# A change to a kernel

A Trainium2 kernel in Tile. Each change is traced through the code before it is run; then its result is given, and at the end why.

## The inputs

From the reference program:

~~~python
D_MODEL = 1024
BATCH = 1
SEQ = 1024
DEPTH = 1
PLE_DIM = 256
RMS_EPS = 1e-6
RET_HEADS = 8
RET_HEAD_DIM = 64
RET_WIDTH = RET_HEADS * RET_HEAD_DIM
RET_CHUNK = 128
RET_GN_EPS = 1e-5
ROPE_BASE = 10000.0
RWKV_HEADS = 8
RWKV_HEAD_DIM = 64
RWKV_WIDTH = RWKV_HEADS * RWKV_HEAD_DIM
DECAY_LORA = 64
AAA_LORA = 64
GATE_LORA = 128
RWKV_GN_EPS = 64e-5
L2_EPS = 1e-12
PEER_HEADS = 8
PEER_N_KEYS = 128
PEER_N_EXPERTS = PEER_N_KEYS * PEER_N_KEYS
PEER_QUERY_DIM = 256
PEER_HALF = PEER_QUERY_DIM // 2
PEER_TOPK = 16
PEER_TOKEN_BLOCK = 128
RET_SIZES = (RET_WIDTH, RET_WIDTH, RET_WIDTH, RET_WIDTH)
RWKV_SIZES = (RWKV_WIDTH, RWKV_WIDTH, RWKV_WIDTH, DECAY_LORA, AAA_LORA, GATE_LORA)
GATE_SIZES = (D_MODEL, D_MODEL)
RET_COLS = sum(RET_SIZES)
RWKV_COLS = sum(RWKV_SIZES)
GATE_COLS = sum(GATE_SIZES)
IN_COLS = RET_COLS + RWKV_COLS + GATE_COLS
kernel_name = 'hybrid_retention_rwkv7_peer_block'
~~~

The reference program's inputs, by name, type and shape:

~~~text
x: float32 [1, 1024, 1024]
p: float32 [1, 1, 1024, 256]
g_mix: float32 [1, 1024]
w_in: float32 [1, 1024, 5888]
ret_gn_g: float32 [1, 512]
rwkv_mu: float32 [1, 1792]
rwkv_w0: float32 [1, 512]
rwkv_w_up: float32 [1, 64, 512]
rwkv_a0: float32 [1, 512]
rwkv_a_up: float32 [1, 64, 512]
rwkv_g_up: float32 [1, 128, 512]
rwkv_k_k: float32 [1, 512]
rwkv_k_a: float32 [1, 512]
rwkv_r_k: float32 [1, 8, 64]
rwkv_gn_g: float32 [1, 512]
rwkv_gn_b: float32 [1, 512]
w_ret_br: float32 [1, 512, 1024]
w_rwkv_br: float32 [1, 512, 1024]
w_o: float32 [1, 1024, 1024]
g_ffn: float32 [1, 1024]
w_pq: float32 [1, 1024, 2048]
peer_sub_keys: float32 [1, 8, 2, 128, 128]
peer_u: float32 [1, 16384, 1024]
peer_v: float32 [1, 16384, 1024]
g_ple: float32 [1, 1024]
w_ple_gate: float32 [1, 1024, 1024]
w_ple_up: float32 [1, 256, 1024]
g_final: float32 [1024]
~~~

## The kernel

This version passes the check below. Parts that the changes do not touch are left out, as marked.

~~~python
import math
from contextlib import ExitStack
import numpy as np
import concourse.bass as bass
import concourse.tile as tile
from concourse import mybir
F32 = mybir.dt.float32
F16 = mybir.dt.float16
F32R = mybir.dt.float32r
BF16 = mybir.dt.bfloat16
I32 = mybir.dt.int32
U32 = mybir.dt.uint32
AF = mybir.ActivationFunctionType
ALU = mybir.AluOpType
AX = mybir.AxisListType
PSUM = bass.MemoryType.PSUM
P = 128
D = 1024
S = 1024
T = 256
NB = T // 128
NC = T // 64
NP = S // T
KAPPA = math.exp(-0.5)
LOWEST = -3.0e38
RET0, RWKV0, GATE0 = 0, 2048, 3840
def _blockdiag(b):
    z = np.zeros((128, 128), np.float32)
    z[:64, :64] = b
    z[64:, 64:] = b
    return z
def make_consts():
    parts, off = [], {}
    def add(name, a):
        off[name] = (sum(p.shape[1] for p in parts), a.shape[1])
        parts.append(np.ascontiguousarray(a, np.float32))
# ... lines 37 to 40 left out
    add("iota", np.tile(np.arange(128)[None], (128, 1)))
    persistent = sum(p.shape[1] for p in parts)
    gam = 1.0 - 2.0 ** (-5.0 - np.arange(8))
    add("rdec", np.repeat(gam ** 128, 64).reshape(4, 128).T)
# ... lines 45 to 48 left out
    add("scanm", np.tile((np.arange(256) % 64 != 0)[None], (128, 1)))
    def lvl(l):
        return ((t[:, None] // (2 * l) == t[None, :] // (2 * l))
                & (t[:, None] % (2 * l) >= l) & (t[None, :] % (2 * l) < l)).astype(np.float32)
    masks = sum(p.shape[1] for p in parts)
    add("causT", i[:, None] <= i[None, :])
    lt = (t[None, :] < t[:, None])
# ... lines 56 to 69 left out
    rot = cs.transpose(0, 1, 3, 2, 4).reshape(S, 4 * 256).astype(f4)
    return np.concatenate(parts, 1), off, (persistent, masks), rot
VEC = [("g_mix", 8), ("g_ffn", 8), ("g_ple", 8), ("rwkv_mu", 14), ("rwkv_w0", 4), ("rwkv_a0", 4),
       ("rwkv_k_k", 4), ("rwkv_k_a", 4), ("rwkv_r_k", 4), ("rwkv_gn_g", 4), ("rwkv_gn_b", 4)]
VOFF = {}
# ... lines 75 to 78 left out
NVEC = _o
def bcast_rows(ap, n):
    return bass.AP(tensor=ap.tensor, offset=ap.offset, ap=[[0, P], [1, n]])
class Builder:
    def __init__(self, ctx, tc, ins, out, off, npers, dbg=None):
        self.ctx, self.tc, self.nc = ctx, tc, tc.nc
        self.i, self.out, self.off, (self.npers, self.nmask) = ins, out, off, npers
        self.dbg = dbg or {}
        self.uid = 0
        self.x2 = {}
        self.work = [(u, k) for u in range(len(self.cfg["units"])) for k in range(len(self.cfg["ju"]))]
        self.kw, self.W = {}, {}
        self.um = None
        self.ph = "s"
    def nm(self, s):
        self.uid += 1
        return f"{self.ph}.{s}_{self.uid}"
    def dump(self, key, ap, dst_slice=None):
        if key in self.dbg:
            d = self.dbg[key]
            self.nc.sync.dma_start(d if dst_slice is None else dst_slice(d), ap)
    def setup(self):
        nc, tc = self.nc, self.tc
        self.q = nc.scalar if self.cfg["mq"] else nc.sync
        self.cp = self.ctx.enter_context(tc.tile_pool(name="cp", bufs=1))
        cp = self.cp
        self.cpers = cp.tile([P, self.npers], F32, name="cpers")
        self.q.dma_start(self.cpers, self.i["c_misc"][:, :self.npers])
        self.ident = self.cpers[:, 0:128]
        self.iota = self.cpers[:, 128:256]
        self.iota16 = cp.tile([P, 16], F16, name="iota16")
        nc.vector.tensor_copy(self.iota16, self.iota[:, 0:16])
        G = self.cfg["group"]
        self.iotag = cp.tile([P, 128, G], BF16, name="iotag")
        nc.vector.tensor_copy(self.iotag, self.iota[:, :, None].to_broadcast([P, 128, G]))
        self.vt = cp.tile([P, NVEC], F32, name="vt")
        self.rw_state = cp.tile([64, 4, 128], F32, name="rw_state")
        self.ret_state = cp.tile([P, 4, 128], F32, name="ret_state")
        nc.vector.memset(self.rw_state, 0.0)
        nc.vector.memset(self.ret_state, 0.0)
        self.omu = cp.tile([P, 14], F32, name="omu")
        self.zlast = cp.tile([P, 14], F32, name="zlast")
        nc.vector.memset(self.zlast, 0.0)
        self.oka = cp.tile([P, 4], F32, name="oka")
# ... lines 123 to 135 left out
    def v(self, name, k=0):
        c = VOFF[name] + k
        return self.vt[:, c:c + 1]
    def const(self, name):
        o, n = self.off[name]
        if o >= self.nmask:
            return self.cmask[:, o - self.nmask:o - self.nmask + n]
        return self.cmix[:, o - self.npers:o - self.npers + n]
    def open_mixers(self):
        nc, tc = self.nc, self.tc
        self.pctx, self.rctx = ExitStack(), ExitStack()
        self.mc = self.rctx.enter_context(tc.tile_pool(name="mc", bufs=1))
        self.wk = self.rctx.enter_context(tc.tile_pool(name="wk", bufs=2))
        self.ps = self.pctx.enter_context(tc.tile_pool(name="psmm", bufs=4, space=PSUM))
        self.pt = self.pf
# ... lines 151 to 153 left out
        self.cmix = self.mc.tile([P, self.nmask - self.npers], F32, name="cmix")
        self.q.dma_start(self.cmix, self.i["c_misc"][:, self.npers:self.nmask])
        self.cmask = self.mc.tile([P, ncols - self.nmask], BF16, name="cmask")
        for c0 in range(self.nmask, ncols, 512):
# ... lines 158 to 175 left out
        for k in range(2):
            RB1 = mc.tile([P, NC, 256], F32, name=f"RB1_{k}")
            RB2 = mc.tile([P, NC, 256], F32, name=f"RB2_{k}")
# ... lines 179 to 193 left out
    def flat(self, name):
        ap = self.i[name]
        n = 1
        for s_ in ap.shape:
            n *= s_
        return bass.AP(tensor=ap.tensor, offset=ap.offset, ap=[[1, n]])
    def mm(self):
        return self.ps.tile([P, 512], F32, tag="mm", name=self.nm("mm"), bufs=self.pb[0])
    def pr(self):
        return self.ps.tile([P, 512], F32, tag=f"pr{self.stm}", name=self.nm("pr"), bufs=self.pb[1])
    def st(self, shape, tag, dtype=F32):
        return self.wk.tile(shape, dtype, tag=f"{tag}{self.stm}", name=self.nm(tag), bufs=1)
    def pf(self):
        return self.ps.tile([P, 512], F32, tag="pf", name=self.nm("pf"), bufs=self.pb[2])
    def weights(self, src):
        nc, wp = self.nc, self.wp
        kc, n = src.shape[0] // P, src.shape[1]
        size, braw, bhi = self.wcfg
        step = min(kc, size // n)
        out = []
        for k0 in range(0, kc, step):
            raw = wp.tile([P, size], F32, tag="raw", name=self.nm("raw"), bufs=braw)
            hi = wp.tile([P, size], F32R, tag="whi", name=self.nm("whi"), bufs=bhi)
            lo = wp.tile([P, size], F32R, tag="wlo", name=self.nm("wlo"), bufs=bhi)
            rv, hv, lv = (t[:, :step * n].rearrange("p (k n) -> p k n", k=step) for t in (raw, hi, lo))
            nc.sync.dma_start(rv, src[k0 * P:(k0 + step) * P, :].rearrange("(k p) n -> p k n", p=P))
            with self.tc.high_priority():
                nc.scalar.copy(hv, rv)
                nc.vector.tensor_sub(lv, rv, hv)
            out += [(hv[:, k], lv[:, k]) for k in range(step)]
        return out
    def plain(self, src):
        kc, n = src.shape[0] // P, src.shape[1]
        size, bufs = self.wcfg[:2]
        step = min(kc, size // n)
        out = []
        for k0 in range(0, kc, step):
            raw = self.wp.tile([P, size], F32, tag="raw", name=self.nm("raw"), bufs=bufs)
            rv = raw[:, :step * n].rearrange("p (k n) -> p k n", k=step)
            self.nc.sync.dma_start(rv, src[k0 * P:(k0 + step) * P, :].rearrange("(k p) n -> p k n", p=P))
            out += [rv[:, k] for k in range(step)]
        return out
    def mm4(self, out, terms):
        for j, (l, r) in enumerate(terms):
            self.nc.tensor.matmul(out, l, r, start=(j == 0), stop=(j == len(terms) - 1))
    def mm3(self, out, terms):
        n = len(terms)
        for j, (lh, ll, rh, rl) in enumerate(terms):
            self.nc.tensor.matmul(out, lh, rh, start=(j == 0), stop=False)
            self.nc.tensor.matmul(out, lh, rl, start=False, stop=False)
            self.nc.tensor.matmul(out, ll, rh, start=False, stop=(j == n - 1))
    def rstd(self, x, eps=1e-6, n=D):
        nc, pool = self.nc, self.npool
        junk = pool.tile([P, D], BF16, tag="stage", name=self.nm("junk"), bufs=3 if pool is self.h1 else 1)
        st = pool.tile([P, 2], F32, tag="st", name=self.nm("st"), bufs=4)
        nc.scalar.activation(junk, x, AF.Square, accum_out=st[:, 0:1])
        nc.vector.tensor_scalar(st[:, 0:1], st[:, 0:1], 1.0 / n, eps, op0=ALU.mult, op1=ALU.add)
        self.rsqrt(st[:, 1:2], st[:, 0:1], pool=pool)
        return st[:, 1:2]
    def rsqrt(self, y, x, wide=None, pool=None):
        V = self.nc.vector
        n = x.shape[-1]
        t = pool.tile([P, n], F32, tag=f"rsq{n}", name=self.nm("rsq"), bufs=2) if pool else self.st([P, n], f"rsq{n}")
        V.tensor_scalar(y.bitcast(I32), x.bitcast(I32), -0.5, 1597463007.0, op0=ALU.mult, op1=ALU.add)
        for step in range(3):
            V.tensor_mul(t, x, y)
            V.scalar_tensor_tensor(t, t, -0.5, y, op0=ALU.mult, op1=ALU.mult)
            if wide is None or step < 2:
                V.scalar_tensor_tensor(y, t, 1.5, y, op0=ALU.add, op1=ALU.mult)
            else:
                sh = list(wide.shape)
                V.scalar_tensor_tensor(wide, t[:, :, None].to_broadcast(sh), 1.5, y[:, :, None].to_broadcast(sh),
                                       op0=ALU.add, op1=ALU.mult)
    def to_T(self, xs, gname, hi, lo):
        nc = self.nc
        for kc in range(8):
            pt = self.mm()[:, :T]
            for tb in range(NB):
                nc.tensor.transpose(pt[:, tb * 128:(tb + 1) * 128], xs[tb][:, kc * 128:(kc + 1) * 128], self.ident)
            g = self.v(gname, kc)
            nc.scalar.activation(hi[:, kc, :], pt, AF.Copy, scale=g)
            nc.vector.scalar_tensor_tensor(lo[:, kc, :], pt, g, hi[:, kc, :], op0=ALU.mult, op1=ALU.subtract)
    def project(self, t0, n):
        self.ph = f"P{t0}"
        nc, h1 = self.nc, self.h1
        self.t0, self.n = t0, n
        self.chunk = n if n <= 512 else n // 2
        hT = [h1.tile([P, 8, n], F32R, tag=f"hT{k}", name=self.nm("hT")) for k in range(2)]
        self.rgn = h1.tile([P, 512], F32, tag="rgn", name=self.nm("rgn"))
        self.q.dma_start(self.rgn, bcast_rows(self.flat("ret_gn_g"), 512))
        self.lora = h1.tile([P, 512], F32, tag="lora", name=self.nm("lora"))
        self.q.dma_start(self.lora[0:64], self.i["rwkv_w_up"][0])
        self.q.dma_start(self.lora[64:128], self.i["rwkv_a_up"][0])
        self.gup = h1.tile([P, 512], F32, tag="gup", name=self.nm("gup"))
        self.q.dma_start(self.gup, self.i["rwkv_g_up"][0])
        for b2 in range(n // T):
            xs = []
            for tb in range(NB):
                self.stm = tb
                x = self.st([P, D], "FQ")
                r0 = t0 + b2 * T + tb * 128
                self.q.dma_start(x, self.i["x"][0, r0:r0 + 128, :])
                r = self.rstd(x)
                nc.vector.tensor_scalar(x, x, r, None, op0=ALU.mult)
                xs.append(x)
            self.to_T(xs, "g_mix", *(h[:, :, b2 * T:b2 * T + T] for h in hT))
        self.hT = hT
    def columns(self, w):
        for c0 in range(0, self.n, self.chunk):
            tt = slice(c0, c0 + self.chunk)
            pz = self.mm()[:, :self.chunk]
            self.mm3(pz, [(*w[kc], self.hT[0][:, kc, tt], self.hT[1][:, kc, tt]) for kc in range(8)])
            yield slice(self.t0 + c0, self.t0 + c0 + self.chunk), pz
    def stage(self, bufs=3):
        return self.h1.tile([P, 512], F32, tag="stage", name=self.nm("stage"), bufs=bufs)
    RWKV_CTS = (12, 13, 0, 4, 8, 1, 5, 9, 2, 6, 10, 3, 7, 11)
    def project_rwkv(self, cts=RWKV_CTS):
        nc, n = self.nc, self.chunk
        w_in = self.i["w_in"][0]
        for ct in cts:
            self.ph = f"Pw{self.t0}"
            w = self.weights(w_in[:, RWKV0 + ct * 128:RWKV0 + ct * 128 + 128])
            mu, omu, last = self.v("rwkv_mu", ct), self.omu[:, ct:ct + 1], self.zlast[:, ct:ct + 1]
            for tt, pz in self.columns(w):
                tmp, z = self.stage()[:, :n], self.stage()[:, :n]
                nc.scalar.activation(tmp, pz, AF.Copy, scale=omu)
                nc.vector.scalar_tensor_tensor(z[:, 1:n], pz[:, 0:n - 1], mu, tmp[:, 1:n], op0=ALU.mult, op1=ALU.add)
                nc.vector.scalar_tensor_tensor(z[:, 0:1], last, mu, tmp[:, 0:1], op0=ALU.mult, op1=ALU.add)
                if tt.stop < S:
                    nc.scalar.copy(last, pz[:, n - 1:n])
                if ct < 12:
                    self.q.dma_start(self.zsd[ct // 4, ct % 4, :, tt], z)
                elif ct == 12:
                    nc.scalar.activation(z[0:64], z[0:64], AF.Tanh)
                    for p in range(4):
                        cols = slice(p * 128, p * 128 + 128)
                        for j, bias in enumerate(("rwkv_w0", "rwkv_a0")):
                            r = slice(j * 64, j * 64 + 64)
                            pw = self.mm()[:, :n]
                            nc.tensor.matmul(pw, self.lora[r, cols], z[r], start=True, stop=True)
                            o = self.stage()[:, :n]
                            nc.scalar.activation(o, pw, AF.Sigmoid, bias=self.v(bias, p))
                            self.q.dma_start(self.zsd[3 + j, p, :, tt], o)
                else:
                    nc.scalar.activation(z, z, AF.Sigmoid)
                    for p in range(4):
                        pg = self.mm()[:, :n]
                        nc.tensor.matmul(pg, self.gup[:, p * 128:p * 128 + 128], z, start=True, stop=True)
                        o = self.stage()[:, :n]
                        nc.scalar.copy(o, pg)
                        self.q.dma_start(self.zsd[5, p, :, tt], o)
    def project_gates(self, cts):
        self.ph = f"Pg{self.t0}"
        nc = self.nc
        w_in = self.i["w_in"][0]
        for ct in cts:
            w = self.weights(w_in[:, GATE0 + ct * 128:GATE0 + ct * 128 + 128])
            for tt, pz in self.columns(w):
                o = self.stage()[:, :self.chunk]
                nc.scalar.activation(o, pz, AF.Sigmoid)
                self.q.dma_start(self.gd[ct % 8, :, ct // 8, tt], o)
    def project_ret(self, cts):
        self.ph = f"Pr{self.t0}"
        nc, wk, hT = self.nc, self.wk, self.hT
        w_in = self.i["w_in"][0]
        for ct in cts:
            w = self.weights(w_in[:, ct * 256:ct * 256 + 256])
            cs = slice(ct * 256, ct * 256 + 256)
            for tb in range(self.n // 128):
                pz = self.mm()[:, :256]
                tt = slice(tb * 128, tb * 128 + 128)
                rows = slice(self.t0 + tb * 128, self.t0 + tb * 128 + 128)
                self.mm3(pz, [(hT[0][:, kc, tt], hT[1][:, kc, tt], *w[kc]) for kc in range(8)])
                o = self.stage()[:, :256]
                if ct < 4:
                    rt = self.h1.tile([P, 2, 128], F32, tag="rot", name=self.nm("rot"), bufs=2)
                    self.q.dma_start(rt, self.i["c_rot"][rows, cs].rearrange("p (a b) -> p a b", a=2))
                    cos = rt[:, 0].rearrange("p (h d) -> p h d", h=4)
                    sin = rt[:, 1].rearrange("p (h d) -> p h d", h=4)
                    z = pz.rearrange("p (h a d) -> p h a d", h=4, a=2)
                    dst = o.rearrange("p (h a d) -> p h a d", h=4, a=2)
                    t2 = self.stage()[:, :256].rearrange("p (h a d) -> p h a d", h=4, a=2)
                    nc.vector.tensor_mul(dst, z, cos[:, :, None, :].to_broadcast([P, 4, 2, 32]))
                    nc.vector.tensor_mul(t2, z, sin[:, :, None, :].to_broadcast([P, 4, 2, 32]))
                    nc.vector.tensor_sub(dst[:, :, 0], dst[:, :, 0], t2[:, :, 1])
                    nc.vector.tensor_add(dst[:, :, 1], dst[:, :, 1], t2[:, :, 0])
                elif ct < 6:
                    nc.scalar.copy(o, pz)
                else:
                    nc.scalar.activation(o, pz, AF.Sigmoid)
                    nc.vector.tensor_mul(o, pz, o)
                    nc.vector.tensor_mul(o, o, self.rgn[:, (ct - 6) * 256:(ct - 6) * 256 + 256])
                self.q.dma_start(self.retd[rows, cs], o)
    def retention(self, hf):
        self.ph = f"T{hf}"
        nc = self.nc
        R = self.ret_state
        for tb in range(NB):
            self.stm = 0
            glob = hf * NB + tb
            rows = slice(glob * 128, glob * 128 + 128)
            zqk = self.st([P, 2, 512], "FQ")
            zq, zk = zqk[:, 0], zqk[:, 1]
            zv = self.st([P, NC + 1, 2, 64], "ST").rearrange("p a b c -> p (a b c)")[:, :512]
            self.q.dma_start(zqk, self.retd[rows, 0:1024].rearrange("p (a b) -> p a b", a=2))
            self.q.dma_start(zv, self.retd[rows, 1024:1536])
            qT = self.st([P, 4, 128], "M")
            kT = self.st([P, 4, 128], "MT")
            for src, dst in ((zq, qT), (zk, kT)):
                pt = self.pr()
# ... lines 404 to 407 left out
            for e in range(2):
                pt = self.pr()
                for p in range(4):
                    nc.tensor.matmul(pt[:, p * 128:(p + 1) * 128], kT[e * 64:e * 64 + 64, p, :],
                                     qT[e * 64:e * 64 + 64, p, :], start=True, stop=True)
                s = self.st([P, 4, 128], ("LT", "X")[e])
                nc.vector.tensor_mul(s, pt.rearrange("p (a b) -> p a b", a=4),
# ... lines 415 to 457 left out
    def rwkv(self, hf):
        for p in range(4):
            self.rwkv_pair(hf, p)
    def rwkv_pair(self, hf, p):
        self.ph = f"R{hf}{p}"
# ... lines 463 to 465 left out
        V = nc.vector
        tt = slice(hf * T, hf * T + T)
        def wT(tag):
            return self.st([P, T], tag)
        def c3(ap):
            return ap.rearrange("p (c t) -> p c t", c=NC)
        def load(j, tag):
            t = wT(tag)
            self.q.dma_start(t, self.zsd[j, p, :, tt])
            return t
        zr, zk, zv, cs, a = (load(j, t) for j, t in enumerate(("zr", "zkk", "zvv", "cs", "aa")))
        V.tensor_tensor_scan(cs, self.const("scanm"), cs, 0.0, op0=ALU.mult, op1=ALU.add)
        E = self.st([P, NC, 65], "E")
# ... lines 479 to 504 left out
        ST = self.st([P, NC + 1, 2, 64], "ST")
# ... lines 506 to 514 left out
        PC = self.st([64, 2, NC], "PC")
        nc.scalar.copy(PC.rearrange("p h c -> p (h c)"), pc[0:64, :2 * NC])
        FQ = self.rwkv_group(self.opsets[p % 2])
# ... lines 518 to 530 left out
        Y = wT("t1")
# ... lines 532 to 548 left out
        for tb in range(NB):
            nc.tensor.matmul(pn[:, tb * 2:tb * 2 + 2], sq[:, tb * 128:tb * 128 + 128], self.const("hsel"),
                             start=True, stop=True)
        st = self.st([P, 2, 2 * NB], "hst")
# ... lines 553 to 556 left out
        for tb in range(NB):
# ... lines 558 to 561 left out
    def rwkv_group(self, ops):
        nc = self.nc
        RB1, RB2 = ops
        V = nc.vector
        def g4(tag):
            return self.st([P, NC, 128], tag)
        def bc(m, n):
            return m[:, None, :].to_broadcast([P, n, 128])
        def j4(t):
            return t.rearrange("p (j n) -> p j n", j=NC)
        M, LT, AM, BN = g4("M"), g4("LT"), g4("AM"), g4("BN")
# ... lines 573 to 586 left out
        for l in (2, 4, 8, 16, 32):
            X = g4("X")
# ... lines 589 to 591 left out
            MT = g4("MT")
# ... lines 593 to 601 left out
        pz = self.pr()
        for j in range(NC):
            nc.tensor.matmul(pz[:, j * 128:j * 128 + 128], M[:, j], BN[:, j], start=True, stop=True)
        Z = BN
        nc.scalar.copy(Z.rearrange("p j n -> p (j n)"), pz)
        FQ = self.st([P, 2, NC, 128], "FQ")
# ... lines 608 to 616 left out
    def branches(self, u):
        self.ph = f"M{u}"
        nc, big = self.nc, self.big
        t0, n = self.cfg["mf"][u]
        yT = big.tile([P, 8, n], F32, tag="yT", name=self.nm("yT"))
        self.q.dma_start(yT, self.yd[:, :, t0:t0 + n])
        mT = big.tile([P, 8, n], F32, tag="mT", name=self.nm("mT"))
        wr, ww = self.i["w_ret_br"][0], self.i["w_rwkv_br"][0]
        for dt in range(8):
            dc = slice(dt * 128, dt * 128 + 128)
            sg = big.tile([P, 2, n], F32, tag="sg", name=self.nm("sg"), bufs=2)
# ... lines 628 to 635 left out
    def w_out(self, u, mT):
        self.ph = f"O{u}"
        nc, big = self.nc, self.big
        t0, n = self.cfg["mf"][u]
        wo = self.i["w_o"][0]
        xs = []
        for tb in range(n // 128):
            x = big.tile([P, D], F32, tag=f"x1_{tb}", name=self.nm("x1"))
# ... lines 644 to 653 left out
        for tb in range(n // 128):
            self.dump("x1", xs[tb], lambda d: d[t0 + tb * 128:t0 + tb * 128 + 128, :])
        return xs
    def norm2(self, u, xs):
        self.ph = f"N{u}"
        nc, big = self.nc, self.big
        V = nc.vector
        t0, n = self.cfg["mf"][u]
        hT = [big.tile([P, 8, n], F32R, tag=tag, name=self.nm("h2T")) for tag in ("yT", "mT")]
        for tb in range(n // 128):
# ... lines 664 to 666 left out
            h2 = big.tile([P, D], F32, tag="row", name=self.nm("h2"))
# ... lines 668 to 671 left out
        for kc in range(8):
            pt = self.mm()[:, :n]
            for tb in range(n // 128):
                nc.tensor.transpose(pt[:, tb * 128:(tb + 1) * 128], xs[tb][:, kc * 128:(kc + 1) * 128], self.ident)
            g = self.v("g_ffn", kc)
            nc.scalar.activation(hT[0][:, kc, :], pt, AF.Copy, scale=g)
            V.scalar_tensor_tensor(hT[1][:, kc, :], pt, g, hT[0][:, kc, :], op0=ALU.mult, op1=ALU.subtract)
        return hT
    def queries(self, u, hT):
        self.ph = f"F{u}"
        nc, big = self.nc, self.big
        t0, n = self.cfg["mf"][u]
        w_pq = self.i["w_pq"][0]
        for h in range(8):
            sk = big.tile([P, 2, 128], F32, tag="sk", name=self.nm("sk"), bufs=2)
            self.q.dma_start(sk, self.skd[:, 2 * h:2 * h + 2, :])
            qs = []
            for c in range(2):
                g = 2 * h + c
                w = self.weights(w_pq[:, g * 128:g * 128 + 128])
                pq = self.mm()[:, :n]
                self.mm3(pq, [(*w[kc], hT[0][:, kc], hT[1][:, kc]) for kc in range(8)])
                qT = big.tile([P, n], F32, tag="qT", name=self.nm("qT"), bufs=3 if n <= T else 2)
                nc.scalar.copy(qT, pq)
                qs.append(qT)
            for b in range(0, n // 128, 2):
                pS = self.pf().rearrange("p (t c n) -> p t c n", t=2, c=2)
                for tb in range(2):
                    for c in range(2):
                        nc.tensor.matmul(pS[:, tb, c, :], qs[c][:, (b + tb) * 128:(b + tb) * 128 + 128], sk[:, c, :],
                                         start=True, stop=True)
                sc = big.tile([P, 2, 2, 128], F32, tag="sc", name=self.nm("sc"), bufs=2)
                nc.scalar.copy(sc, pS)
                b0 = t0 // 128 + b
                self.q.dma_start(self.scd[b0:b0 + 2, :, h].rearrange("b p c n -> p b c n"), sc)
    def choose(self, b):
        self.ph = f"S{b}"
        tv = self.sel.tile([P, 8, 2, 16], F32, tag="tv", name=self.nm("tv"), bufs=1)
        ti = self.sel.tile([P, 8, 2, 16], U32, tag="ti", name=self.nm("ti"), bufs=1)
        for h in range(0, 8, 2):
            sc = self.sel.tile([P, 2, 2, 128], F32, tag="oh", name=self.nm("sc"), bufs=2)
            self.q.dma_start(sc, self.scd[b, :, h:h + 2])
            for k in range(2):
                for c in range(2):
                    self.top16(tv[:, h + k, c, :], ti[:, h + k, c, :], sc[:, k, c, :])
        self.select(b, tv, ti)
    def top16(self, v, i, s):
        V = self.nc.vector
        V.max(v[:, 0:8], s)
        V.max_index(i[:, 0:8], v[:, 0:8], s)
        V.match_replace(s, v[:, 0:8], s, LOWEST)
        V.max(v[:, 8:16], s)
        V.max_index(i[:, 8:16], v[:, 8:16], s)
    BOXES = [(0, 1, 16), (1, 3, 8), (4, 4, 4), (8, 8, 1)]
    cfg = dict(nv=5, parts=((0, 256), (256, 768)), mq=0, vq=1, wp1=(512, 4, 4), mf=((0, 256), (256, 256), (512, 512)), wp2=(512, 5, 3), nu=3,
               group=16, nab=2, aact=(1, 4), lp=1, nmore=2, nx=3, lb=2, early=(0, 1, 2, 6), tail=(3, 4, 5, 7), nk=4, late=0, units=((0, 384), (384, 384)), ju=((0, 32), (32, 32), (64, 32), (96, 32)),
               order="[0 x0 r T0 g ] { M0 O0 N0 F0 } [1 x1 S0 S1 r T1 R2 D0 T2 R3 T3 g D1 ] "
                     "{ M1 O1 N1 F1 ( M2 S2 O2 } < N2 S3 F2 D2 W ) ",
               later=("W1 D3 S4 D4 S5 D5", "S6 G6 S7 G7"))
    def select(self, b, tv, ti):
        self.ph = f"S{b}"
        nc, wk = self.nc, self.sel
        V = nc.vector
        def t(tag, dt, shape=(8, 16)):
            return wk.tile([P, *shape], dt, tag=tag, name=self.nm(tag), bufs=2 if tag == "oh" else 1)
        cand = t("oh", F32, (8, 64))
# ... lines 738 to 744 left out
        V.tensor_copy(tih, ti)
        bv, bp = t("bv", F32), t("bp", I32)
        for h in range(8):
            self.top16(bv[:, h, :], bp[:, h, :].bitcast(U32), cand[:, h, :])
        m, n = t("m", I32), t("n", I32)
        rank = t("rank", F16, (2, 8, 16))
        V.tensor_scalar(m, bp, 3, None, op0=ALU.logical_shift_right)
        V.tensor_scalar(n, bp, 2, None, op0=ALU.logical_shift_right)
        V.scalar_tensor_tensor(m, n, -5.0, m, op0=ALU.add, op1=ALU.max)
        V.scalar_tensor_tensor(m, bp, -47.0, m, op0=ALU.add, op1=ALU.max)
        V.tensor_scalar(rank[:, 0], m, -1.0, 0.0, op0=ALU.add, op1=ALU.max)
        V.tensor_scalar(m, bp, 16.0, -8.0, op0=ALU.is_ge, op1=ALU.mult)
        V.tensor_scalar(n, bp, 40.0, -4.0, op0=ALU.is_ge, op1=ALU.mult)
        V.tensor_add(m, m, n)
        V.tensor_scalar(n, bp, 56.0, -3.0, op0=ALU.is_ge, op1=ALU.mult)
        V.scalar_tensor_tensor(m, n, 15.0, m, op0=ALU.add, op1=ALU.add)
        V.tensor_tensor(m, bp, m, op=ALU.bitwise_and)
        V.tensor_copy(rank[:, 1], m)
        ijf = t("ijf", F32, (2, 8, 16))
        sh = [P, 4, 16, 16]
        i16 = self.iota16[:, None, None, :].to_broadcast(sh)
        for c in range(2):
            for hh in (slice(0, 4), slice(4, 8)):
                oh = t("oh", F32, (8, 64)).rearrange("p a b -> p (a b)").bitcast(F16)
                oh = oh.rearrange("p (h k n) -> p h k n", h=4, k=16)
# ... lines 770 to 783 left out
        pt = self.pt()[:, :256]
# ... lines 785 to 794 left out
    def open_dots(self, n):
        up = ExitStack()
        self.up = up.enter_context(self.tc.tile_pool(name=self.nm("up"), bufs=1, side="right"))
        self.nu = n
        return up
    def dots(self, b, direct=False):
        self.ph = f"D{b}"
        nc, up = self.nc, self.up
        V = nc.vector
        rows = slice(b * 128, b * 128 + 128)
        def t128(tag, dt=F32, bufs=1):
            return up.tile([P, 128], dt, tag=tag, name=self.nm(tag), bufs=bufs)
# ... lines 807 to 809 left out
        h2 = up.tile([P, D], F32, tag="u_h2", name=self.nm("u_h2"), bufs=1)
# ... lines 811 to 833 left out
    def row(self, k):
        more = self.cfg["nmore"] if self.um else 0
        if k % (self.nu + more) < self.nu:
            return self.up.tile([P, D], F32, tag="u", name=self.nm("u"), bufs=self.nu)
        return self.um.tile([P, D], F32, tag="u", name=self.nm("u"), bufs=more)
    def direct(self):
        b, ids, t = self.gather
        self.ph = f"G{b}"
        nc, up = self.nc, self.up
        V = nc.vector
        rows = slice(b * 128, b * 128 + 128)
        table = self.i["peer_v"][0]
        x = up.tile([P, D], F32, tag="u_h2", name=self.nm("u_x"), bufs=1)
# ... lines 847 to 857 left out
    def open_values(self):
        vc = ExitStack()
        e = vc.enter_context
        self.wl.append(e(self.tc.tile_pool(name="wl1", bufs=1)))
        self.vp = e(self.tc.tile_pool(name="vp", bufs=2))
        if self.cfg["nmore"]:
            self.um = e(self.tc.tile_pool(name="um", bufs=1))
        self.pacc = e(self.tc.tile_pool(name="pacc", bufs=6, space=PSUM))
        pw = e(self.tc.tile_pool(name="pw", bufs=2, space=PSUM))
        self.pt = self.pw = lambda: pw.tile([P, 512], F32, tag="pw", name=self.nm("pw"))
        return vc
    def open_first(self):
        wc = ExitStack()
        self.wl = [wc.enter_context(self.tc.tile_pool(name="wl0", bufs=1, side="right"))]
        self.wb = wc.enter_context(self.tc.tile_pool(name="wb", bufs=2, side="right"))
        def pw():
            self.stm = 1 - self.stm
            return self.pr()
        self.pw = pw
        return wc
    def keys(self, b):
        self.ph = f"K{b}"
        nc, wb = self.nc, self.wb
        V = nc.vector
        rows = slice(b * 128, b * 128 + 128)
        ijf = wb.tile([P, 2, 128], F32, tag="ijf", name=self.nm("ijf"), bufs=1)
        self.q.dma_start(ijf, self.ijd[:, :, rows])
        ij = wb.tile([P, 2, 128], BF16, tag="ij", name=self.nm("ij"), bufs=self.cfg["nk"])
        V.tensor_copy(ij, ijf)
        neg = wb.tile([P, 128], F32, tag="neg", name=self.nm("neg"), bufs=self.cfg["nk"])
        nc.scalar.activation(neg, ijf[:, 0], AF.Copy, scale=-1.0)
        w3 = wb.tile([P, 3, 128], BF16, tag="w3", name=self.nm("w3"), bufs=self.cfg["nk"])
        w = wb.tile([P, 128], F32, tag="w", name=self.nm("w"), bufs=1)
        self.q.dma_start(w, self.wd[rows, :])
        pt = self.pw()
        nc.tensor.transpose(pt[:, :128], w, self.ident)
        rest = wb.tile([P, 128], F32, tag="rest", name=self.nm("rest"), bufs=1)
# ... lines 895 to 900 left out
    def build(self, i):
        u, k = self.work[i]
        self.ph = f"W{u}"
        nc, wb = self.nc, self.wb
        V = nc.vector
        t0, n = self.cfg["units"][u]
        j0, nj = self.cfg["ju"][k]
        W = self.wl[i % 2].tile([P, nj, n], F32, tag="W", name=self.nm("W"))
        G = self.cfg["group"]
        for g0 in range(0, n, G):
            A = wb.tile([P, 128 * G], BF16, tag="A", name=self.nm("A"), bufs=self.cfg["nab"])
            B = wb.tile([P, 3, nj, G], BF16, tag="B", name=self.nm("B"), bufs=self.cfg["nab"])
            one = wb.tile([P, nj, G], BF16, tag="one", name=self.nm("one"))
            pw = self.pw()
            b = (t0 + g0) // 128
            if b not in self.kw:
                self.kw[b] = self.keys(b)
                self.ph = f"W{u}"
            ij, w3, neg = self.kw[b]
            tt = slice(g0 % 128, g0 % 128 + G)
            if (g0 // G) % self.cfg["aact"][1] >= self.cfg["aact"][0]:
                At = A.rearrange("p (i t) -> p t i", t=G)
                V.tensor_tensor(A.rearrange("p (i t) -> p i t", t=G), self.iotag,
                                ij[:, None, 0, tt].to_broadcast([P, 128, G]), op=ALU.is_equal)
            else:
                At = A.rearrange("p (t i) -> p t i", t=G)
                for t in range(G):
                    nc.scalar.activation(At[:, t], self.iota, AF.Square, bias=neg[:, tt.start + t:tt.start + t + 1])
                nc.scalar.activation(A, A, AF.Relu, scale=-1.0, bias=1.0)
            V.tensor_tensor(one, self.iotag[:, j0:j0 + nj],
                            ij[:, None, 1, tt].to_broadcast([P, nj, G]), op=ALU.is_equal)
            V.tensor_mul(B, one[:, None].to_broadcast([P, 3, nj, G]),
                         w3[:, :, None, tt].to_broadcast([P, 3, nj, G]))
            for t in range(G):
                for k in range(3):
                    nc.tensor.matmul(pw[:, t * nj:t * nj + nj], At[:, t], B[:, k, :, t], start=(k == 0), stop=(k == 2))
            nc.scalar.copy(W[:, :, g0:g0 + G].rearrange("p j t -> p t j"), pw[:, :G * nj].rearrange("p (t j) -> p t j", t=G))
        return W
    def stream(self, u, k, W, acc):
        self.ph = f"V{u}"
        nc, vp = self.nc, self.vp
        table = self.i["peer_v"][0].rearrange("(a b) d -> a b d", b=128)
        j0, nj = self.cfg["ju"][k]
        for jj in range(nj):
            j = j0 + jj
            v = vp.tile([P, D], F32, tag="v", name=self.nm("v"), bufs=self.cfg["nv"])
            nc.sync.dma_start(v, table[:, j, :])
            for tb in range(len(acc)):
                for h in range(2):
                    nc.tensor.matmul(acc[tb][h], W[:, jj, tb * 128:tb * 128 + 128], v[:, h * 512:h * 512 + 512],
                                     start=(j == 0), stop=(j == 127))
    def later(self, steps):
        for step in steps.split():
            if step[0] == "S":
                self.choose(int(step[1:]))
            elif step[0] == "W":
                self.W[int(step[1:])] = self.build(int(step[1:]))
            else:
                self.dots(int(step[1:]), step[0] == "G")
    def values(self):
        V, nc, vp = self.nc.vector, self.nc, self.vp
        self.q = nc.scalar if self.cfg["vq"] else nc.sync
        units, nk, work, W = self.cfg["units"], len(self.cfg["ju"]), self.work, self.W
        for i, (u, k) in enumerate(work):
            if i == len(work) - 1:
                self.first.close()
                self.open_tail()
                self.direct()
            if k == 0:
                self.later(self.cfg["later"][u])
                acc = [[self.pacc.tile([P, 512], F32, tag="acc", name=self.nm("acc")) for _ in range(2)]
                       for _ in range(units[u][1] // 128)]
            self.stream(u, k, W.pop(i), acc)
            if i == len(work) - 1:
                for b in self.cfg["early"]:
                    with self.tc.high_priority() if self.cfg["lp"] else ExitStack():
                        self.tail(b, True)
            if k == nk - 1:
                self.add_up(u, acc)
            if i + 2 < len(work) and (k < nk - 1 or not self.cfg["late"]):
                W[i + 2] = self.build(i + 2)
    def add_up(self, u, acc):
        self.ph = f"V{u}"
        nc, vp = self.nc, self.vp
        t0, n = self.cfg["units"][u]
        for tb in range(n // 128):
            rows = slice(t0 + tb * 128, t0 + tb * 128 + 128)
            x = vp.tile([P, D], F32, tag="x", name=self.nm("x"), bufs=self.cfg["nx"])
            self.q.dma_start(x, self.x1d[rows, :])
            with self.tc.high_priority():
                for h in range(2):
                    cols = slice(h * 512, h * 512 + 512)
                    nc.vector.tensor_add(x[:, cols], x[:, cols], acc[tb][h])
                self.q.dma_start(self.x2d[rows, :], x)
            self.dump("x2", x, lambda d: d[rows, :])
    def open_tail(self):
        self.npool = self.tk = self.up_ctx.enter_context(self.tc.tile_pool(name="tk", bufs=2, side="right"))
        self.ph = "L"
        self.wt = self.tk.tile([P, 10, D], F32, tag="wt", name="wt", bufs=1)
        for src, k0, n in ((self.i["w_ple_up"][0], 8, 2), (self.i["w_ple_gate"][0], 0, 8)):
            self.q.dma_start(self.wt[:, k0:k0 + n], src.rearrange("(k p) n -> p k n", p=P))
        self.gfin = self.tk.tile([P, D], F32, tag="gfin", name="gfin", bufs=1)
        self.q.dma_start(self.gfin, bcast_rows(self.flat("g_final"), D))
    def tail(self, b, early=False):
        self.ph = f"L{b}"
        nc, tk = self.nc, self.tk
        V = nc.vector
        rows = slice(b * 128, b * 128 + 128)
        def t(tag, n, bufs=self.cfg["lb"]):
            return tk.tile([P, n], F32, tag=tag, name=self.nm(tag), bufs=bufs)
# ... lines 1011 to 1013 left out
        pt = self.pw()[:, :256]
        for kc in range(2):
            nc.tensor.transpose(pt[:, kc * 128:kc * 128 + 128], pp[:, kc * 128:kc * 128 + 128], self.ident)
        nc.scalar.copy(pT, pt.rearrange("p (k n) -> p k n", k=2))
        if b in self.x2:
            x = self.x2[b]
        else:
            x = t("x2", D)
            self.q.dma_start(x, self.x2d[rows, :])
        hT = t("hT", D).rearrange("p (k n) -> p k n", k=8)
        for half in range(2):
            pt = self.pw()
            for j in range(4):
                kc = half * 4 + j
                nc.tensor.transpose(pt[:, j * 128:j * 128 + 128], x[:, kc * 128:kc * 128 + 128], self.ident)
                nc.scalar.activation(hT[:, kc], pt[:, j * 128:j * 128 + 128], AF.Copy, scale=self.v("g_ple", kc))
        r = self.rstd(x)
        for h in range(2):
            cs = slice(h * 512, h * 512 + 512)
            po = self.pw() if early else self.pacc.tile([P, 512], F32, tag="acc", name=self.nm("po"))
            self.mm4(po, [(hT[:, kc], self.wt[:, kc, cs]) for kc in range(8)])
            sg = t("sg", 512)
            nc.scalar.activation(sg, po, AF.Sigmoid, scale=r)
            pu = self.pw() if early else self.pacc.tile([P, 512], F32, tag="acc", name=self.nm("pu"))
            self.mm4(pu, [(pT[:, kc], self.wt[:, 8 + kc, cs]) for kc in range(2)])
            V.tensor_mul(sg, sg, pu)
            V.tensor_add(x[:, cs], x[:, cs], sg)
        r = self.rstd(x)
        o = t("o", D)
        V.scalar_tensor_tensor(o, x, r, self.gfin, op0=ALU.mult, op1=ALU.mult)
        self.q.dma_start(self.out[0, rows, :], o)
    def open_weights(self, ctx, name, size, raw, hi, side="left"):
        self.wcfg = (size, raw, hi)
        self.wp = ctx.enter_context(self.tc.tile_pool(name=name, bufs=2, side=side))
    def open_part(self):
        h1 = ExitStack()
        self.npool = self.h1 = h1.enter_context(self.tc.tile_pool(name=self.nm("h1"), bufs=1, side="right"))
        self.open_weights(h1, self.nm("wp1"), *self.cfg["wp1"], "right")
        return h1
    def open_big(self, side="right"):
        bg = ExitStack()
        self.npool = self.big = bg.enter_context(self.tc.tile_pool(name=self.nm("big"), bufs=1, side=side))
        return bg
    def mixers(self):
        up = self.open_dots(self.cfg["nu"])
        self.sel = up.enter_context(self.tc.tile_pool(name="sel", bufs=1, side="right"))
        self.open_mixers()
        mT, xs, h2T = {}, {}, {}
        for step in self.cfg["order"].split():
            op, k = step[0], int(step[1:] or 0)
            if op == "[":
                pools = self.open_part()
                self.project(*self.cfg["parts"][k])
            elif op == "{":
                pools = ExitStack()
                self.open_weights(pools, self.nm("wp2"), *self.cfg["wp2"], "right")
                pools.push(self.open_big())
            elif op == "(":
                self.rctx.close()
                last = ExitStack()
                self.open_weights(last, self.nm("wp2"), *self.cfg["wp2"])
                last.push(self.open_big("left"))
            elif op == "<":
                self.first = self.open_first()
            elif op == ")":
                last.close()
            elif op == "W":
                self.W[0] = self.build(0)
            elif op in "]}":
                pools.close()
            elif op == "w":
                self.project_rwkv()
            elif op == "x":
                for p in range(4):
                    self.project_rwkv(self.RWKV_CTS[3 * p + (2 if p else 0):3 * p + 5])
                    self.rwkv_pair(k, p)
            elif op == "r":
                self.project_ret(range(8))
            elif op == "g":
                self.project_gates(range(16))
            elif op == "R":
                self.rwkv(k)
            elif op == "Q":
                self.rwkv_pair(k // 10, k % 10)
            elif op == "T":
                self.retention(k)
            elif op == "M":
                mT[k] = self.branches(k)
            elif op == "O":
                xs[k] = self.w_out(k, mT[k])
            elif op == "N":
                h2T[k] = self.norm2(k, xs[k])
            elif op == "F":
                self.queries(k, h2T[k])
            elif op == "S":
                self.choose(k)
            else:
                self.dots(k)
        self.pctx.close()
        self.up_ctx = up
        return up
    def run(self):
        self.setup()
        up = self.mixers()
        vc = self.open_values()
        self.values()
        for b in self.cfg["tail"]:
            self.tail(b)
        vc.close()
        up.close()
_INS = ["x", "p", "g_mix", "w_in", "ret_gn_g", "rwkv_mu", "rwkv_w0", "rwkv_w_up", "rwkv_a0", "rwkv_a_up", "rwkv_g_up",
        "rwkv_k_k", "rwkv_k_a", "rwkv_r_k", "rwkv_gn_g", "rwkv_gn_b", "w_ret_br", "w_rwkv_br", "w_o", "g_ffn", "w_pq",
        "peer_sub_keys", "peer_u", "peer_v", "g_ple", "w_ple_gate", "w_ple_up", "g_final"]
def kernel(**inputs):
# ... lines 1128 to 1130 left out
    cmisc, off, npers, rot = make_consts()
# ... lines 1132 to 1134 left out
    for name, a in given.items():
        arrays[f"in_{name}_dram"] = a
        ins[name] = nc.dram_tensor(f"in_{name}_dram", a.shape, mybir.dt.from_np(a.dtype), kind="ExternalInput").ap()
    out = nc.dram_tensor("out_0_dram", (1, S, D), F32, kind="ExternalOutput").ap()
# ... lines 1139 to 1144 left out
~~~

## The check

Each version is built for the chip and then run in the instruction-level simulator with its race detector on. The run must end, and the outputs must be finite and agree with the reference within bounds. A version can fail by a data race, a semaphore race, a deadlock, NaN or inf, wrong values, a read of memory that it has not written, or a refusal by the build. The simulator fills memory that was never written with NaN and refuses most reads of bytes that still belong to an earlier tile. Tile gives a tile its slot at its first write; tiles of one tag take their slots in the order in which the code first writes them, while other ready work may be reordered; a deadlock over slots is found when the kernel is built.

## Change 1, to the kernel above

~~~diff
--- before.py
+++ after.py
@@ -88,7 +88,7 @@
         self.x2 = {}
         self.work = [(u, k) for u in range(len(self.cfg["units"])) for k in range(len(self.cfg["ju"]))]
         self.kw, self.W = {}, {}
-        self.um = None
+        self.um, self.hT = None, {}
         self.ph = "s"
     def nm(self, s):
         self.uid += 1
@@ -242,9 +242,12 @@
             self.nc.tensor.matmul(out, lh, rh, start=(j == 0), stop=False)
             self.nc.tensor.matmul(out, lh, rl, start=False, stop=False)
             self.nc.tensor.matmul(out, ll, rh, start=False, stop=(j == n - 1))
-    def rstd(self, x, eps=1e-6, n=D):
-        nc, pool = self.nc, self.npool
-        junk = pool.tile([P, D], BF16, tag="stage", name=self.nm("junk"), bufs=3 if pool is self.h1 else 1)
+    def rstd(self, x, eps=1e-6, n=D, stream=False):
+        nc, pool = self.nc, self.cp if stream else self.npool
+        if stream:
+            junk = self.st([P, NC, 128], "MT").rearrange("p a b -> p (a b)").bitcast(BF16)
+        else:
+            junk = pool.tile([P, D], BF16, tag="stage", name=self.nm("junk"), bufs=1)
         st = pool.tile([P, 2], F32, tag="st", name=self.nm("st"), bufs=4)
         nc.scalar.activation(junk, x, AF.Square, accum_out=st[:, 0:1])
         nc.vector.tensor_scalar(st[:, 0:1], st[:, 0:1], 1.0 / n, eps, op0=ALU.mult, op1=ALU.add)
@@ -266,19 +269,19 @@
                                        op0=ALU.add, op1=ALU.mult)
     def to_T(self, xs, gname, hi, lo):
         nc = self.nc
+        n = len(xs) * 128
         for kc in range(8):
-            pt = self.mm()[:, :T]
-            for tb in range(NB):
+            pt = self.mm()[:, :n]
+            for tb in range(len(xs)):
                 nc.tensor.transpose(pt[:, tb * 128:(tb + 1) * 128], xs[tb][:, kc * 128:(kc + 1) * 128], self.ident)
             g = self.v(gname, kc)
             nc.scalar.activation(hi[:, kc, :], pt, AF.Copy, scale=g)
             nc.vector.scalar_tensor_tensor(lo[:, kc, :], pt, g, hi[:, kc, :], op0=ALU.mult, op1=ALU.subtract)
     def project(self, t0, n):
         self.ph = f"P{t0}"
-        nc, h1 = self.nc, self.h1
+        h1 = self.h1
         self.t0, self.n = t0, n
         self.chunk = n if n <= 512 else n // 2
-        hT = [h1.tile([P, 8, n], F32R, tag=f"hT{k}", name=self.nm("hT")) for k in range(2)]
         self.rgn = h1.tile([P, 512], F32, tag="rgn", name=self.nm("rgn"))
         self.q.dma_start(self.rgn, bcast_rows(self.flat("ret_gn_g"), 512))
         self.lora = h1.tile([P, 512], F32, tag="lora", name=self.nm("lora"))
@@ -286,23 +289,30 @@
         self.q.dma_start(self.lora[64:128], self.i["rwkv_a_up"][0])
         self.gup = h1.tile([P, 512], F32, tag="gup", name=self.nm("gup"))
         self.q.dma_start(self.gup, self.i["rwkv_g_up"][0])
-        for b2 in range(n // T):
+        for c0 in range(t0, t0 + n, self.chunk):
+            if c0 not in self.hT:
+                self.normed(c0, self.chunk, h1)
+    def normed(self, c0, n, pool):
+        self.ph = f"H{c0}"
+        hT = [pool.tile([P, 8, n], F32R, tag=f"hT{k}", name=self.nm("hT")) for k in range(2)]
+        for b0 in range(0, n, T):
+            m = min(T, n - b0)
             xs = []
-            for tb in range(NB):
+            for tb in range(m // 128):
                 self.stm = tb
                 x = self.st([P, D], "FQ")
-                r0 = t0 + b2 * T + tb * 128
+                r0 = c0 + b0 + tb * 128
                 self.q.dma_start(x, self.i["x"][0, r0:r0 + 128, :])
-                r = self.rstd(x)
-                nc.vector.tensor_scalar(x, x, r, None, op0=ALU.mult)
+                r = self.rstd(x, stream=True)
+                self.nc.vector.tensor_scalar(x, x, r, None, op0=ALU.mult)
                 xs.append(x)
-            self.to_T(xs, "g_mix", *(h[:, :, b2 * T:b2 * T + T] for h in hT))
-        self.hT = hT
+            self.to_T(xs, "g_mix", *(h[:, :, b0:b0 + m] for h in hT))
+        self.hT[c0] = hT
     def columns(self, w):
         for c0 in range(0, self.n, self.chunk):
-            tt = slice(c0, c0 + self.chunk)
+            hT = self.hT[self.t0 + c0]
             pz = self.mm()[:, :self.chunk]
-            self.mm3(pz, [(*w[kc], self.hT[0][:, kc, tt], self.hT[1][:, kc, tt]) for kc in range(8)])
+            self.mm3(pz, [(*w[kc], hT[0][:, kc], hT[1][:, kc]) for kc in range(8)])
             yield slice(self.t0 + c0, self.t0 + c0 + self.chunk), pz
     def stage(self, bufs=3):
         return self.h1.tile([P, 512], F32, tag="stage", name=self.nm("stage"), bufs=bufs)
@@ -354,14 +364,15 @@
                 self.q.dma_start(self.gd[ct % 8, :, ct // 8, tt], o)
     def project_ret(self, cts):
         self.ph = f"Pr{self.t0}"
-        nc, wk, hT = self.nc, self.wk, self.hT
+        nc = self.nc
         w_in = self.i["w_in"][0]
         for ct in cts:
             w = self.weights(w_in[:, ct * 256:ct * 256 + 256])
             cs = slice(ct * 256, ct * 256 + 256)
             for tb in range(self.n // 128):
                 pz = self.mm()[:, :256]
-                tt = slice(tb * 128, tb * 128 + 128)
+                c0 = tb * 128 // self.chunk * self.chunk
+                hT, tt = self.hT[self.t0 + c0], slice(tb * 128 - c0, tb * 128 - c0 + 128)
                 rows = slice(self.t0 + tb * 128, self.t0 + tb * 128 + 128)
                 self.mm3(pz, [(hT[0][:, kc, tt], hT[1][:, kc, tt], *w[kc]) for kc in range(8)])
                 o = self.stage()[:, :256]
@@ -723,8 +734,8 @@
         V.max(v[:, 8:16], s)
         V.max_index(i[:, 8:16], v[:, 8:16], s)
     BOXES = [(0, 1, 16), (1, 3, 8), (4, 4, 4), (8, 8, 1)]
-    cfg = dict(nv=5, parts=((0, 256), (256, 768)), mq=0, vq=1, wp1=(512, 4, 4), mf=((0, 256), (256, 256), (512, 512)), wp2=(512, 5, 3), nu=3,
-               group=16, nab=2, aact=(1, 4), lp=1, nmore=2, nx=3, lb=2, early=(0, 1, 2, 6), tail=(3, 4, 5, 7), nk=4, late=0, units=((0, 384), (384, 384)), ju=((0, 32), (32, 32), (64, 32), (96, 32)),
+    cfg = dict(nv=7, parts=((0, 256), (256, 768)), mq=0, vq=1, wp1=(512, 4, 4), mf=((0, 256), (256, 256), (512, 512)), wp2=(512, 5, 3), nu=3,
+               group=16, nab=2, aact=(1, 4), lp=1, nmore=1, nx=2, bp=(), lb=2, early=(0, 1, 2, 6), tail=(3, 4, 5, 7), nk=4, late=0, units=((0, 384), (384, 384)), ju=((0, 32), (32, 32), (64, 32), (96, 32)),
                order="[0 x0 r T0 g ] { M0 O0 N0 F0 } [1 x1 S0 S1 r T1 R2 D0 T2 R3 T3 g D1 ] "
                      "{ M1 O1 N1 F1 ( M2 S2 O2 } < N2 S3 F2 D2 W ) ",
                later=("W1 D3 S4 D4 S5 D5", "S6 G6 S7 G7"))
@@ -978,7 +989,8 @@
             if k == nk - 1:
                 self.add_up(u, acc)
             if i + 2 < len(work) and (k < nk - 1 or not self.cfg["late"]):
-                W[i + 2] = self.build(i + 2)
+                with self.tc.high_priority() if i in self.cfg["bp"] else ExitStack():
+                    W[i + 2] = self.build(i + 2)
     def add_up(self, u, acc):
         self.ph = f"V{u}"
         nc, vp = self.nc, self.vp
@@ -1064,6 +1076,9 @@
             if op == "[":
                 pools = self.open_part()
                 self.project(*self.cfg["parts"][k])
+            elif op == "+":
+                self.pre = self.rctx.enter_context(self.tc.tile_pool(name="pre", bufs=1))
+                self.normed(self.cfg["parts"][1][0], self.cfg["parts"][1][1] // 2, self.pre)
             elif op == "{":
                 pools = ExitStack()
                 self.open_weights(pools, self.nm("wp2"), *self.cfg["wp2"], "right")
~~~

### Trace

1. The diff, hunk by hunk.
 - `__init__`: `self.hT` becomes a dict.
 - `rstd`: gains `stream`. With it, scratch comes from wk tag `MT{stm}` and the statistics from pool `cp` (tags `st`, `rsq1`). Without it, junk is tag `stage`, `bufs=1`.
 - `to_T`: width follows `len(xs)`.
 - `project`: the single `[P, 8, n]` pair is gone; a loop over chunks calls `normed(c0, self.chunk, h1)`.
 - `normed` (new): allocates `hT0`, `hT1` as `[P, 8, n]` F32R per chunk and stores the pair under `self.hT[c0]`.
 - `columns` and `project_ret`: look the pair up by chunk start.
 - `cfg`: `nv` 5 to 7, `nmore` 2 to 1, `nx` 3 to 2, new `bp=()`; `order` and `parts` unchanged.
 - `values`: optional `high_priority` around `build`.
 - `mixers`: a new step `+` that would normalise the first chunk of part 1 into a pool `pre`.

2. `rstd` with `stream`. Does the junk view match x? `self.st([P, NC, 128], "MT")` has NC = 256/64 = 4, so 512 fp32 or 2048 bytes. The bitcast to BF16 gives 1024 columns, equal to `x` of `[P, D]`. The tag `MT0`/`MT1` has the same 2 KiB shape in `retention` (`[P, 4, 128]`) and in `g4("MT")`. Each call writes the scratch before anything could read it, and nothing reads it. Statistics: `st[:, 0:1]` is written by `accum_out` before the `tensor_scalar` reads it, and `rsqrt` writes `y` before using it. The operands are SBUF only and legal for ScalarE and VectorE. This part closes on these lines.

3. Non-stream calls. Printed callers without `stream` are the ones in `tail`; those in `norm2` are partly left out, so nothing is guessed there. The old expression gave 3 buffers only when the pool was `h1`, and 1 otherwise. Those pools keep 1, so no change of slots follows.

4. `to_T` widths. Part 1 has n = 768, so `chunk = n // 2 = 384`. `normed(256, 384, h1)` runs b0 = 0 with m = 256 (two rows, r0 = 256 and 384), then b0 = 256 with m = 128 (one row, r0 = 512). For the last, `pt` is 128 wide, one transpose is issued, and the outputs are `h[:, :, 256:384]`. `normed(640, 384, h1)` loads rows 640, 768, then 896. Every column of each tile is covered. The indices are right.

5. Lookup keys. In part 0, n = 256 and chunk = 256, so the key is 0; `columns` asks `self.hT[0 + 0]`. In part 1 the keys are 256 and 640; `columns` asks 256 + 0 and 256 + 384 = 640. In `project_ret`, tb = 0 gives c0 = 0 and tt 0:128; tb = 2 gives c0 = 256 // 384 * 384 = 0 and tt 256:384; tb = 3 gives 384 // 384 * 384 = 384, key 640 and tt 0:128; tb = 5 gives key 640 and tt 256:384. Names and slices agree with what `normed` writes.

6. Slots of `hT0` and `hT1`. How many does `h1` give? `open_part` says `tile_pool(name=self.nm("h1"), bufs=1, side="right")`, and `pool.tile([P, 8, n], F32R, tag=f"hT{k}", ...)` passes no `bufs`. Each tag therefore has one slot. In part 0 there is one trip, so one tile per tag. In part 1 the loop `for c0 in range(t0, t0 + n, self.chunk)` makes two trips, at 256 and 640, and both test `c0 not in self.hT`. Is key 256 already present? Only `+` would put it there with pool `pre`, and the `order` string reads `"[0 x0 r T0 g ] { M0 O0 N0 F0 } [1 x1 ...`, with no `+`. Hence both chunks allocate in `h1` under the same one-slot tags.

7. Is that survivable by waiting? The first write of the 640 pair (the `nc.scalar.activation(hi[:, kc, :], ...)` at kc = 0) needs the slot of the 256 pair, which is released only after all accessors of the 256 pair. Those accessors are every chunk-0 matmul of part 1: `x1` (14 column tiles), `r` (8) and finally `g` (16). So the 640 pair could be written only after the chunk-0 matmul of the last gate tile.

8. Can the chunk-0 matmuls all run first? Take `project_rwkv` with cts 12, 13, 0. `wp1=(512, 4, 4)` gives size 512 and `bhi = 4`. For n = 128, `step = min(8, 512 // 128) = 4`, so one `weights` call takes two `whi` tiles. Cts 12 and 13 fill all four slots. Ct 0's first `whi` tile needs ct 12's first tile released. Ct 12's weights are read in both trips of `columns`: trip 0 with the 256 pair, trip 1 with `self.hT[640]`. Trip 1 waits for the 640 pair to be written.

9. The chain closes on itself: ct 0's weights wait for ct 12's trip-1 matmuls; those wait for the writes of the 640 pair; those wait for release of the 256 pair; that release waits for ct 0's trip-0 matmuls (and all later ones), which wait for ct 0's weights. Reordering ready work does not break it, because every link is a data dependency or a slot wait. Engine choice and priority do not matter either. The previous single 768-wide tile had no such second allocation.

10. Remaining places. In `row`, `k % (3 + 1) < 3` sends one of four rows to `um`, which has one buffer; consistent. Space: the `vp` tiles named `v` and `x` go from 5 + 3 to 7 + 2 of 4 KiB, plus 4 KiB, and `um` gives 4 KiB back; `h1` loses 24 KiB of the old 48 KiB, since each pair is 2 × 8 × 384 × 4 bytes = 24 KiB. `cp` grows by the small `st` and `rsq1` tiles only. The full total cannot be formed from the printed lines. `bp=()` makes `i in self.cfg["bp"]` always false, so `build` is ordered as before.

11. Could something fail before the cycle? No out-of-range index, missing key or illegal operand was found in steps 2 to 5, and no printed space growth is large. The slot cycle of step 9 is certain on every schedule and appears while the build orders part 1, before any simulation. The forecast is a deadlock over the one slot of `hT0`/`hT1`, found at build.

Verdict before the run: it deadlocks (chance of passing: 3 in 100).

### Result

The version deadlocked.

~~~text
DeadlockException: Deadlock detected!
Tile R12.E_1434_6446 (needed by I-6447, InstMemset from kernel.py::490) is waiting for a slot of tag 'E0' of pool 'wk' (bufs=1); all of that tag's slots are held by R10.E_1214_5430.
Tile R13.E_1544_6954 (needed by I-6955, InstMemset from kernel.py::490) is waiting for a slot of tag 'E1' of pool 'wk' (bufs=1); all of that tag's slots are held by R11.E_1324_5938.
Tile Pw256.whi_1174_5195 (needed by I-5198, InstTensorCopy from kernel.py::221) is waiting for a slot of tag 'whi' of pool 'F0.wp1_1037' (bufs=4); all of that tag's slots are held by Pw256.whi_1102_4925, Pw256.whi_1105_4931, Pw256.whi_1146_5080, Pw256.whi_1149_5086.
Tile Pw256.raw_1197_5344 (needed by I-5347, InstDMACopy from kernel.py::219) is waiting for a slot of tag 'raw' of pool 'F0.wp1_1037' (bufs=4); all of that tag's slots are held by Pw256.raw_1173_5194, Pw256.raw_1176_5200, Pw256.raw_1185_5269, Pw256.raw_1188_5275.
Tile Pr256.rot_1681_7744 (needed by I-7745, InstDMACopy from kernel.py::381) is waiting for a slot of tag 'rot' of pool 'F0.h1_1036' (bufs=2); all of that tag's slots are held by Pr256.rot_1673_7676, Pr256.rot_1677_7710.
Tile H640.FQ_1089_4874 (needed by I-4875, InstDMACopy from kernel.py::305) is waiting for a slot of tag 'FQ0' of pool 'wk' (bufs=1); all of that tag's slots are held by H640.FQ_1073_4798.
Tile H640.mm_1083_4844 (needed by I-4845, InstMatmult from kernel.py::276) is waiting for a slot of tag 'mm' of pool 'psmm' (bufs=2); all of that tag's slots are held by H640.mm_1081_4834, H640.mm_1082_4839.
Tile H640.hT_1071_4796 (needed by I-4837, InstActivation from kernel.py::278) is waiting for a slot of tag 'hT0' of pool 'F0.h1_1036' (bufs=1); all of that tag's slots are held by H256.hT_1041_4668.
If the tiles on a line above must be live at the same time, raise bufs= for their tag or give some of them another tag.
  line 1154, in kernel: with tile.TileContext(nc) as tc:
~~~

## Trying a fix

Steps 6 to 9 found this: H640.hT_1071 waits for 'hT0' (bufs=1), held by H256.hT_1041, while Pw256.whi_1174 waits on four held 'whi' slots. The repair must let both part-1 pairs live together: one slot per chunk that `project` itself normalises.

~~~diff
--- before.py
+++ after.py
@@ -290,10 +290,10 @@
         self.gup = h1.tile([P, 512], F32, tag="gup", name=self.nm("gup"))
         self.q.dma_start(self.gup, self.i["rwkv_g_up"][0])
-        for c0 in range(t0, t0 + n, self.chunk):
-            if c0 not in self.hT:
-                self.normed(c0, self.chunk, h1)
-    def normed(self, c0, n, pool):
+        todo = [c0 for c0 in range(t0, t0 + n, self.chunk) if c0 not in self.hT]
+        for c0 in todo:
+            self.normed(c0, self.chunk, h1, len(todo))
+    def normed(self, c0, n, pool, bufs=1):
         self.ph = f"H{c0}"
-        hT = [pool.tile([P, 8, n], F32R, tag=f"hT{k}", name=self.nm("hT")) for k in range(2)]
+        hT = [pool.tile([P, 8, n], F32R, tag=f"hT{k}", name=self.nm("hT"), bufs=bufs) for k in range(2)]
         for b0 in range(0, n, T):
             m = min(T, n - b0)
~~~

Part 1 gets two slots per tag, so the 640 pair is written without waiting for the last gate matmul. Two pairs of 24 KiB equal the 48 KiB of the passing kernel's 768-wide pair; part 0 keeps one slot. The `vp` and `um` changes cancel in total. The remaining risks are the few bytes added to `cp`, whose full space total cannot be recounted, and a second slot fault in the rearranged buffers; both look small. Chance of passing: 91 in 100.

The patched version passed the check.

The pass confirms that one slot per chunk cures the deadlock, and that the two-slot version fits the memory; it was not run on a chip. The patch keeps the per-chunk tiles and adds no order. It gives up the 24 KiB that `h1` would have saved in part 1. With no `+` in `order`, the run did not exercise that step, so a `todo` of one chunk in part 1 is unproven.

## Why change 1 failed

A one-slot tag admits a later tile only when the earlier one is released, and a tile is released only after all its accessors, reads and writes. The one slot comes from the pool's `bufs=1`, and the message names the tile that holds it. Here `columns` reads both pairs for each column tile, so with two `mm` and four `whi` slots the 256 pair cannot be released before the 640 pair is written. Before the change, a single 768-wide tile per tag held both chunks, so one slot was enough.

On a chip. The build stops while the instructions are being ordered, so no program exists and nothing reaches a chip.

The trace in hindsight. Steps 6 to 9 decided it and hold: one slot per `hT` tag, two trips in part 1, and four `whi` slots filled by cts 12 and 13. They leave out the `mm` tag, whose two slots close a shorter circle: both are held by tiles of the 640 pair's transposes, which wait for the `hT0` slot, while ct 12's first trip, which must read the 256 pair, needs an `mm` tile that comes after them in the code. Recounted, 2 × 8 × 384 × 4 bytes is 24576, so step 10's 24 KiB stands, and the lookups of step 5 give keys 256 and 640 as stated. Step 10 left the space total open, since it rests on lines left out; the patched version passed with both pairs in `h1`, so that total fits, though its size stays unknown.

To carry over. When one wide tile is split into per-chunk tiles that later loops read in turn, check that the tag has a slot for every chunk live at once, and follow the weight and PSUM slots held by the loop that reads both.
